# A change to a kernel

A Trainium2 kernel in raw Bass. Each change is traced through the code before it is run; then its result is given, and at the end why.

## The inputs

From the reference program:

~~~python
D_MODEL = 1024
BATCH = 1
SEQ = 512
DEPTH = 1
RET_HEADS = 4
RET_DK = 128
RET_DV = 256
RET_CHUNK = 128
ROPE_BASE = 10000.0
ATT_PATTERNS = ((128, 1), (512, 4), (2048, 16))
ATT_GROUPS = 3
ATT_HEADS_PER_GROUP = 4
ATT_HEADS = ATT_GROUPS * ATT_HEADS_PER_GROUP
ATT_DH = 128
ATT_QBLOCK = 128
REL_BUCKETS = 32
REL_MAX_EXACT = REL_BUCKETS // 2
REL_MAX_DIST = 2048
N_EXPERTS = 32
TOP_K = 4
D_EXPERT = D_MODEL
SWIGLU_LIMIT = 7.0
SWIGLU_ALPHA = 1.702
MOE_BLOCK = 128
EPS = 1e-6
GN_EPS = 1e-5
RET_QK_W = RET_HEADS * RET_DK
RET_V_W = RET_HEADS * RET_DV
ATT_W = ATT_HEADS * ATT_DH
ATT_OUT_W = ATT_HEADS_PER_GROUP * ATT_DH
IN_SPLITS = (RET_QK_W, RET_QK_W, RET_V_W, RET_V_W, ATT_W, ATT_W, ATT_W, D_MODEL, D_MODEL)
IN_W = 9728
MIX_WIDTH = D_MODEL
DA_HEADS = 4
DA_QK_DIM = 64
DA_V_DIM = 2 * DA_QK_DIM
DA_WIDTH = DA_HEADS * DA_V_DIM
GLA_HEADS = 4
GLA_V_DIM = 64
GLA_K_DIM = GLA_V_DIM // 2
GLA_WIDTH = GLA_HEADS * GLA_V_DIM
GLA_GATE_RANK = 16
GLA_GATE_NORM = 16.0
def setup_inputs(seed=0):
    out = dict(first_inputs(seed))
    for name, value in second_inputs(seed + 1).items():
        if name != "x":
            out[name + "_2"] = value
    for name, value in third_inputs(seed + 2).items():
        if name != "x":
            out[name + "_3"] = value
    return out
def setup_inputs(seed=0):
    import zlib
    import numpy as np
    out = dict(_drawn_inputs(seed))
    spreads = {}
    factors = {'b_mlp1': 5.074,
     'b_mlp2': 5.02,
     'rwkv_k_k_3': 6.966,
     'rwkv_ln_w_3': 8.0,
     'rwkv_ln_b_3': 8.0,
     'norm_final_3': 2.692}
    for name, (base, spread) in spreads.items():
        noise = np.random.default_rng([zlib.crc32(name.encode()), seed]).standard_normal(out[name].shape)
        drawn = base * np.exp(spread * noise) if base else spread * noise
        out[name] = jnp.asarray(drawn.astype(out[name].dtype))
    for name, factor in factors.items():
        out[name] = (out[name] * factor).astype(out[name].dtype)
    return out
~~~

## The kernel

This version passes the check below. Parts that the changes do not touch are left out, as marked.

~~~python
import math
from contextlib import ExitStack
from dataclasses import dataclass
from typing import Callable
import numpy as np
import concourse.bass as bass
from concourse import mybir
F32 = mybir.dt.float32
F32R = mybir.dt.float32r
I32 = mybir.dt.int32
ALU = mybir.AluOpType
ACT = mybir.ActivationFunctionType
AX = mybir.AxisListType.X
P = 128
D = 1024
S = 512
NT = S // P
# ... lines 18 to 23 left out
EXPERTS = 32
TOPK = 4
CAP = 128
# ... lines 27 to 54 left out
class Kit:
    def __init__(self, nc, ctx, A, out, stream):
# ... lines 57 to 59 left out
        self.hT = self.sb(ctx, "hT", [P, KD, S])
        self.ident = self.sb(ctx, "identity", [P, P])
        self.ones = self.sb(ctx, "ones", [P, P])
        self.ps = ctx.enter_context(nc.psum_tensor("psum", [P, 8, 512], F32))
        self.landed = [self.sem(f"slot{i}_landed") for i in range(RING)]
# ... lines 65 to 75 left out
        self.loads, self.loads_n = self.sem("loads"), 0
# ... lines 77 to 79 left out
    def sb(self, ctx, name, shape, dt=F32):
        return ctx.enter_context(self.nc.sbuf_tensor(name, shape, dt))
    def sem(self, name):
        sem = self.ctx.enter_context(self.nc.semaphore(name))
# ... lines 84 to 100 left out
    def load(self, eng, dst, src, **kw):
        eng.dma_start(dst, src, **kw).then_inc(self.loads, 16)
# ... lines 103 to 114 left out
    def slot(self, n, width=512):
# ... lines 116 to 136 left out
def linear(K, stage, kind, src, per_unit, act=None, dve=None, act_runs_ahead=2):
# ... lines 138 to 202 left out
class SplitAhead:
    def __init__(self, K, n):
        self.K, self.nc = K, K.nc
# ... lines 206 to 228 left out
    def make_low(self, po, n, place):
        raw, high, low = self.views(n, place)
        po.wait_ge(self.K.rounded, self.number(n, place))
        self.nc.gpsimd.tensor_tensor(low, raw, high.bitcast(F32), ALU.subtract).then_inc(self.K.split, 1)
# ... lines 233 to 238 left out
class SplitWeights(SplitAhead):
    def __init__(self, K, stage, last=None):
# ... lines 241 to 259 left out
    def used(self, ins, place):
# ... lines 261 to 288 left out
def linear_split(K, stage, kind, src, per_unit, act=None, dve=None, act_runs_ahead=2, paired=True, tiles=None,
                 after=None, guests=(), lead=None, parts=None, hold=False):
# ... lines 291 to 412 left out
        def scalar(sc, follow=None):
# ... lines 414 to 424 left out
        def vector(ve, follow=None):
# ... lines 426 to 468 left out
        self.K, self.vectors, self.at, r = K, vectors, {}, 0
# ... lines 470 to 481 left out
        K, r = self.K, self.n
# ... lines 483 to 487 left out
class Norm:
    def __init__(self, K, name, ctx, scale, shift, dst=None, pair=None, xn=None, junk=None):
        self.K, self.nc, self.scale, self.shift, self.dst, self.pair = K, K.nc, scale, shift, dst, pair
# ... lines 491 to 508 left out
    def dve_normed(self, ve):
# ... lines 510 to 513 left out
        nc.vector.tensor_scalar(ss[:, 0, :], ss[:, 0, :], 1.0 / D, EPS, ALU.mult, ALU.add).then_inc(self.var, 1)
# ... lines 515 to 528 left out
        bias = self.shift[:, k:k + 1] if self.shift is not None else 0.0
# ... lines 530 to 568 left out
class Modulation:
    def __init__(self, K, stage, ctx, c_cols, bias_cols, bias, gates, mods, gains, vector, sections, chunk, part_banks,
                 total_banks):
        self.K, self.nc, self.c, self.bias_cols, self.bias = K, K.nc, c_cols, bias_cols, bias
# ... lines 573 to 593 left out
    def act_begin(self, sc):
        self.nc.scalar.activation(self.cv, self.c, ACT.Sigmoid).then_inc(self.sig_done, 1)
    def dve_constants(self, ve):
        K, nc = self.K, self.nc
# ... lines 598 to 610 left out
        K, ahead = self.K, len(self.part_banks)
# ... lines 612 to 633 left out
    def dve_section(self, ve, i):
        K, nc, out, s = self.K, self.nc, self.total(i), self.sections[i]
# ... lines 636 to 642 left out
        nc.vector.tensor_tensor(self.diag[:, :, :], out.rearrange("p (k q) -> p k q", q=P),
                                K.ident[:, :].unsqueeze(1).to_broadcast([P, 4, P]), ALU.mult).then_inc(self.evac, 1)
# ... lines 645 to 648 left out
        bias = lambda sec: self.bias_cols[:, KD * (2 * i + sec % 3):KD * (2 * i + sec % 3) + KD]
# ... lines 650 to 658 left out
def enter(K, C, M, norm):
# ... lines 660 to 662 left out
    with nc.Block() as block:
        @block.sync
        def _(sp):
# ... lines 666 to 670 left out
            sp.nop().then_inc(norm.x_ready, 2 * NT)
# ... lines 672 to 689 left out
        def _(pe):
            pe.wait_ge(K.loads, K.loads_n)
# ... lines 692 to 713 left out
class Final:
    def __init__(self, K, name, ctx, gain):
        self.K, self.nc, self.gain = K, K.nc, gain
# ... lines 717 to 747 left out
    def dve_var(self, ve, t):
# ... lines 749 to 752 left out
        self.nc.vector.tensor_scalar(ss[:, t, 0:1], ss[:, t, 0:1], 1.0 / D, EPS, ALU.mult, ALU.add).then_inc(self.var, 1)
# ... lines 754 to 759 left out
def leave_and_enter(K, gain, C, key, C3, rows, dst, pair, xn, gb, bias, lam, M):
# ... lines 761 to 766 left out
    with ExitStack() as ctx:
# ... lines 768 to 770 left out
        with nc.Block() as block:
# ... lines 772 to 781 left out
            def _(sc):
# ... lines 783 to 797 left out
                for t in (1, 3):
                    nc.scalar.activation(K.x[:, t, :], N.xn[:, t, :], ACT.Copy, scale=r1[:, t:t + 1]).then_inc(residual, 1)
# ... lines 800 to 805 left out
            def _(ve):
# ... lines 807 to 814 left out
                nc.vector.tensor_scalar(s1[:, :], s1[:, :], 1.0 / D, EPS, ALU.mult, ALU.add).then_inc(var, 1)
# ... lines 816 to 821 left out
                nc.vector.tensor_scalar(s2[:, :], s2[:, :], 1.0 / D, EPS, ALU.mult, ALU.add).then_inc(var2, 1)
# ... lines 823 to 849 left out
def add_residual(K, stage, src, per_unit, gate=None, norm=None, final=None, guests=(), lead=None, parts=None):
    nc = K.nc
    tiles, after = K.sem(f"{stage}_tiles"), norm or final
# ... lines 853 to 904 left out
def retention(K, pair, retpair, spare, name, rel, hot, jobs):
# ... lines 906 to 912 left out
    with ExitStack() as ctx:
# ... lines 914 to 926 left out
        bias = BiasTables(K, name, ctx, rel, hot, jobs, AG * AH, 2,
                          [K.hT[:, a:a + 3, :].rearrange("p a n -> p (a n)") for a in (5, 2)])
        ps = K.ps
        with nc.Block() as block:
# ... lines 931 to 940 left out
            def _(pe):
# ... lines 942 to 955 left out
                for h in range(RH):
# ... lines 957 to 966 left out
                    else:
                        pe.wait_ge(K.loads, K.loads_n)
# ... lines 969 to 991 left out
            def _(sc):
# ... lines 993 to 997 left out
                for h in range(RH):
# ... lines 999 to 1018 left out
                    nc.scalar.activation(sg[:, :, :].rearrange("p t n -> p (t n)"),
                                         ps[:, 6:8, :].rearrange("p t n -> p (t n)"), ACT.Sigmoid).then_inc(g_done, 1)
# ... lines 1021 to 1028 left out
            def _(ve):
                def low_output(h):
                    ve.wait_ge(out_done, h + 1)
                    nc.vector.tensor_tensor(retpair[:, 1, 2 * h:2 * h + 2, :], ps[:, 2:4, :],
                                            retpair[:, 0, 2 * h:2 * h + 2, :].bitcast(F32), ALU.subtract).then_inc(low_done, 1)
                bias.dve_begin(ve)
                bias.dve_rows(ve)
                ve.wait_ge(K.loads, K.loads_n)
# ... lines 1037 to 1080 left out
class BiasTables:
    def __init__(self, K, name, ctx, rel, hot_dram, jobs, heads, bank, room):
        self.K, self.nc, self.rel, self.hot_dram, self.jobs, self.heads = K, K.nc, rel, hot_dram, jobs, heads
# ... lines 1084 to 1096 left out
    def sp_spread(self, sp):
# ... lines 1098 to 1105 left out
        for i, (_, _, w, step, base, table) in enumerate(self.jobs):
            src = self.scratch[i, base:base + P * (w - step)].rearrange("(p w) -> p w", w=w - step)
            sp.dma_start(table, src[:, 0:table.shape[1]]).then_inc(self.spread, 16)
# ... lines 1109 to 1124 left out
        self.K, self.nc, n_ = K, K.nc, lambda s: K.sem(f"b2_lam_{s}")
# ... lines 1126 to 1140 left out
        K, nc, gq, lv = self.K, self.nc, self.gq, self.lv
# ... lines 1142 to 1150 left out
        K, nc = self.K, self.nc
# ... lines 1152 to 1154 left out
def dilated(K, pair, attT, T0, T12, M):
# ... lines 1156 to 1161 left out
    scale = float(P) ** -0.5
    ps = K.ps
    with ExitStack() as ctx:
# ... lines 1165 to 1174 left out
        with nc.Block() as block:
# ... lines 1176 to 1253 left out
            def _(sc):
# ... lines 1255 to 1261 left out
                for h in range(AH):
# ... lines 1263 to 1283 left out
                    for c in range(4):
                        u = 4 * h + c
                        sc.wait_ge(maxed, u + 1)
                        nc.scalar.activation(s[:, u % 2, :], s[:, u % 2, :], ACT.Exp, bias=nm[:, u % 2:u % 2 + 1],
                                             scale=1.0, accum_out=l[:, u % 2:u % 2 + 1]).then_inc(softmax, 1)
# ... lines 1289 to 1340 left out
def route(K, wr, br, posm, gate, gsplit, units, tokens, h_rows):
# ... lines 1342 to 1344 left out
    exp_in, exp_out, loads0, counted = K.sem("rt_expin"), K.sem("rt_expout"), K.loads_n, K.sem("rt_counted")
# ... lines 1346 to 1348 left out
    unit_e, unit_f, unit_at, unit_last = units
    h_bank = lambda t: K.ps[:, 4 + 2 * (t % 2):6 + 2 * (t % 2), :]
    E = EXPERTS
    with ExitStack() as ctx:
# ... lines 1353 to 1373 left out
        with nc.Block() as block:
# ... lines 1375 to 1387 left out
            def _(pe):
                pe.wait_ge(K.loads, loads0 + 80)
# ... lines 1390 to 1416 left out
                nc.tensor.matmul(listing, K.ones[:, :], spread[:, :, :], start=True, stop=True).then_inc(listed, 1)
# ... lines 1418 to 1429 left out
            def _(ve):
                nc.vector.tensor_reduce(sums[:, :], K.ident[:, :].rearrange("p (g e) -> p e g", g=4), AX, ALU.add)\
                    .then_inc(sums_made, 1)
                ve.wait_ge(K.loads, loads0 + 80)
# ... lines 1434 to 1445 left out
                for t in range(NT):
                    K.dve_link(nc.vector.tensor_tensor_scan(cnt[:, :], K.ones[:, 0:E], same[:, t, :],
# ... lines 1448 to 1451 left out
                nc.vector.tensor_tensor(lg[:, :, :], lg[:, :, :], m8[:, :, 0:1].to_broadcast([P, NT, E]),
                                        ALU.subtract).then_inc(masked, 1)
# ... lines 1454 to 1461 left out
                K.dve_link(nc.vector.tensor_tensor(g, g, ssum[:, :].unsqueeze(2).to_broadcast([P, NT, E]), ALU.mult))
                K.dve_link(nc.vector.tensor_copy(gsplit[:, :, 0, :], g))
                nc.vector.tensor_tensor(gsplit[:, :, 1, :], g, gsplit[:, :, 0, :].bitcast(F32), ALU.subtract)
# ... lines 1465 to 1469 left out
                K.dve_link(nc.vector.tensor_scalar(posm[:, :, 0:E], posm[:, :, 0:E], 1.0, None, ALU.subtract))
                for far in range(spans):
                    h = held[:, :].rearrange("p (e b) -> p e b", b=spans)[:, :, far]
                    K.dve_link(nc.vector.tensor_scalar(h, K.ps[:, 2, 0:E], float(CAP * (far + 1)), None, ALU.is_gt))
                K.dve_link(nc.vector.tensor_tensor_scan(rank[:, :], K.ones[:, 0:E * spans], held[:, :], -1.0,
                                                        ALU.mult, ALU.add))
                K.dve_link(nc.vector.scalar_tensor_tensor(hit[:, :], rank[:, :], place[:, 0:1], held[:, :], ALU.is_equal,
                                                          ALU.mult))
                K.dve_link(nc.vector.tensor_tensor(lst[:, :, :], hit[:, :].unsqueeze(1).to_broadcast([P, 2, E * spans]),
                                                   code[:, :, :], ALU.mult))
                K.dve_link(nc.vector.tensor_reduce(found[:, :], lst[:, :, :], AX, ALU.add))
                nc.vector.tensor_tensor(spread[:, :, :], K.ident[:, 0:SPILLS].unsqueeze(1).to_broadcast([P, 2, SPILLS]),
                                        found[:, :].unsqueeze(2).to_broadcast([P, 2, SPILLS]), ALU.mult)\
                    .then_inc(found_done, 1)
                K.dve_link(nc.vector.memset(unit_f[:, EXPERTS:], 0.0))
                K.dve_link(nc.vector.memset(unit_at[:, :], 0.0))
                K.dve_link(nc.vector.tensor_copy(unit_f[:, 0:EXPERTS], number[:, :]))
                ve.wait_ge(listed, 1)
                K.dve_link(nc.vector.tensor_copy(unit_f[:, EXPERTS:EXPERTS + SPILLS], listing[:, 0, :]))
                K.dve_link(nc.vector.tensor_copy(unit_at[:, EXPERTS:EXPERTS + SPILLS], listing[:, 1, :]))
                K.dve_link(nc.vector.tensor_copy(unit_e[:, :], unit_f[:, :]))
                K.dve_link(nc.vector.tensor_scalar(unit_last[:, :], rank[:, E * spans - 1:], float(EXPERTS), None,
                                                   ALU.add))
# ... lines 1493 to 1498 stand in the diff
        n_ = lambda s: K.sem(f"moe_{s}")
        self.used, self.high, self.low = n_("used"), n_("high"), n_("low")
        self.picked, self.placed, self.read, self.staged = n_("picked"), n_("placed"), n_("read"), n_("staged")
        self.esel = n_("esel")
        self.gathered, self.scattered = K.moe_gathered, K.moe_scattered
        self.x_turned, self.xe_high, self.xe = n_("x_turned"), n_("xe_high"), n_("xe")
        self.clamped, self.sig, self.act_done = n_("clamped"), n_("sig"), n_("act_done")
# ... lines 1506 to 1515 left out
    def act_high(self, sc, u, j):
        chunk = j // 2
        sc.wait_ge(self.landed[self.ring_slot(chunk)], u * 32 + 16 * (chunk // RING + 1))
        sc.wait_ge(self.used, u * PER + (j - HALVES + 1))
# ... lines 1520 to 1523 left out
    def dve_low(self, ve, u, j):
        ve.wait_ge(self.high, u * PER + (j + 1))
        self.nc.vector.tensor_tensor(self.B["low"][:, j % HALVES, :], self.raw(j),
                                     self.B["high"][:, j % HALVES, :].bitcast(F32), ALU.subtract).then_inc(self.low, 1)
    def wait_low(self, eng, u, j):
        eng.wait_ge(self.low, u * PER + (j + 1))
    def split(self, part, eng, u, js, ahead):
        for j in js:
            if j < PER:
                part(eng, u, j)
            elif ahead:
                part(eng, u + 1, j - PER)
    def dve_pick(self, ve, v, first=False):
        nc, B = self.nc, self.B
        e = ve.value_load(B["unit_e"][0:1, bass.ds(v, 1)], min_val=0, max_val=EXPERTS - 1)
        if not first:
            ve.wait_ge(self.placed, v)
        at, pos = B["unit_at"][:, bass.ds(v, 1)], B["ps_posm"][:, :, bass.ds(e, 1)]
        nc.vector.tensor_copy(B["gcol"][:, :, 2:4], B["ps_gate"][:, :, :, bass.ds(e, 1)].rearrange("p t s a -> p t (s a)"))
        nc.vector.scalar_tensor_tensor(B["gcol"][:, :, 0:1], pos, at, B["from_end"].unsqueeze(2), ALU.subtract, ALU.subtract)
        nc.vector.scalar_tensor_tensor(B["pick"][:, :, :], pos.to_broadcast([P, NT, CAP]), at,
                                       B["iota"].unsqueeze(1).to_broadcast([P, NT, CAP]), ALU.subtract, ALU.is_equal)\
            .then_inc(self.picked, 1)
    def dve_stage(self, ve, v, first=False):
        nc, B = self.nc, self.B
        ve.wait_ge(self.placed, v + 1)
        if not first:
            ve.wait_ge(self.kept, v)
        nc.vector.tensor_scalar(B["source"][:, :], B["ps_place"][:, 0:1], -1.0, None, ALU.mult)
        nc.vector.tensor_reduce(B["gate_u"][:, bass.ds(v, 1)], B["ps_place"][:, 2:4], AX, ALU.add)\
# ... lines 1554 to 1561 stand in the diff
        flat = lambda part: B["xe"][:, part, :, :].rearrange("p k n -> p (k n)")
        self.nc.vector.tensor_tensor(flat(1), self.K.ps[:, 4:6, :].rearrange("p a n -> p (a n)"),
                                     flat(0).bitcast(F32), ALU.subtract).then_inc(self.xe, 1)
    def dve_y(self, ve, u, m):
        B = self.B
        if m == 0:
            ve.wait_ge(self.scattered, u * 16 + 16)
        ve.wait_ge(self.used, u * PER + (PER - 1 + m))
        self.nc.vector.scalar_tensor_tensor(B["ye"][:, m * 512:(m + 1) * 512], self.K.ps[:, 6 + m, :],
                                            B["gate_u"][:, bass.ds(u, 1)], B["gates_f"][:, m * 512:(m + 1) * 512],
                                            ALU.mult, ALU.mult).then_inc(self.y_ready, 1)
    def dve_unit(self, ve, u, ahead=True):
        nc, B = self.nc, self.B
        def low(*js):
            self.split(self.dve_low, ve, u, js, ahead)
        def low_of_turned(c):
            ve.wait_ge(self.aT_high, u * 4 + (c + 1))
            out = B["aT"][:, :, 2 * c:2 * c + 2, :]
            nc.vector.tensor_tensor(out[:, 1, :, :].rearrange("p a b -> p (a b)"), self.K.ps[:, 3, 0:256],
# ... lines 1581 to 1598 stand in the diff
        multiply(0)
        if ahead:
            self.dve_stage(ve, u + 1)
        low(10)
# ... lines 1603 to 1632 left out
    def pool_gather(self, po, v, first=False):
# ... lines 1634 to 1637 left out
        self.nc.gpsimd.indirect_dma_start(self.B["xg"][:, :], None, self.B["h_rows"],
                                          bass.IndirectOffsetOnAxis(ap=self.B["source"][:, 0:1], axis=0))\
            .then_inc(self.gathered, 16)
    def pool_keep(self, po, u):
# ... lines 1642 to 1644 left out
        self.nc.gpsimd.tensor_copy(self.B["rows"][:, :], self.B["source"][:, :]).then_inc(self.kept, 1)
# ... lines 1646 to 1650 left out
    def pool_scatter(self, po, u):
# ... lines 1652 to 1654 left out
        self.nc.gpsimd.indirect_dma_start(self.B["y_rows"],
                                          bass.IndirectOffsetOnAxis(ap=self.B["target"][:, 0:1], axis=0),
# ... lines 1657 to 1665 left out
        self.nc.scalar.activation(self.B["xe"][:, 0, :, :].rearrange("p k n -> p (k n)"),
                                  self.K.ps[:, 4:6, :].rearrange("p a n -> p (a n)"), ACT.Copy).then_inc(self.xe_high, 1)
    def act_unit(self, sc, u, ahead=True):
        nc, B = self.nc, self.B
# ... lines 1670 to 1678 stand in the diff
            nc.scalar.activation(B["aT"][:, 0, 2 * c:2 * c + 2, :].rearrange("p a b -> p (a b)"),
                                 self.K.ps[:, 3, 0:256], ACT.Copy).then_inc(self.aT_high, 1)
        high(6, 7, 8, 9)
# ... lines 1682 to 1696 left out
    def pe_place(self, pe, v, first=False):
        nc, B = self.nc, self.B
        out = B["ps_place"]
# ... lines 1700 to 1702 left out
        nc.tensor.matmul(out, B["eye"][:, :], B["slot_base"][:, :], start=True, stop=False)
        for t in range(NT):
            ins = nc.tensor.matmul(out, B["pick"][:, t, :], B["gcol"][:, t, :], start=False, stop=(t == NT - 1))
# ... lines 1706 to 1712 left out
    def pe_unit(self, pe, u, ahead=True):
        nc, ps, B = self.nc, self.K.ps, self.B
        def turn(c):
            pe.wait_ge(self.act_done, u * 4 + (c + 5))
# ... lines 1717 to 1721 left out
        def product(out, lhs, j, k0, started):
            pe.wait_ge(self.high, u * PER + (j + 1))
# ... lines 1724 to 1729 left out
            for k in range(2):
                ins = nc.tensor.matmul(out, lhs[:, 0, k0 + k, :], low[:, k, :], start=False, stop=(k0 + k == KD - 1))
            ins.then_inc(self.used, 1)
# ... lines 1733 to 1739 stand in the diff
            if c:
                turn(c - 1)
            if c == 0 and ahead:
# ... lines 1743 to 1754 left out
def expert_source(A, e, chunk):
    return A["w_experts"][bass.ds(e, 1), chunk].rearrange("e p n -> p (e n)")
def mixture(K, posm, gate, gsplit, units, rows, gates_f):
    nc, A, ring = K.nc, K.A, K.stream
    first, last = ring.span["moe"]
    unit_e, unit_f, unit_at, unit_last = units
    h_rows, y_rows = rows
    assert last - first == RING and 12 % RING == 0 and PER % HALVES == 0 and PER % 6 == 0
    loads0, after = K.loads_n, SplitAhead(K, last)
    with ExitStack() as ctx:
# ... lines 1765 to 1785 stand in the diff
        y_complete = K.sem("moe_y_complete")
        pair = lambda t: K.ps[:, 6 * ((t + 1) % 2):6 * ((t + 1) % 2) + 2, :]
        with nc.Block() as block:
            @block.sync
            def _(sp):
# ... lines 1791 to 1797 stand in the diff
                    X.wait_low(sp, u, 2 * chunk + 1)
                    sp.dma_start(K.ring[:, X.ring_slot(chunk), :], expert_source(A, e, (chunk + RING) % 12))\
                        .then_inc(X.landed[X.ring_slot(chunk)], 16)
                n1 = sp.value_load(unit_last[0:1, 0:1], min_val=EXPERTS - 1, max_val=EXPERTS + SPILLS - 1)
# ... lines 1802 to 1805 left out
                with sp.Fori(0, n1) as u:
                    e = sp.value_load(unit_e[0:1, bass.ds(u, 1)], min_val=0, max_val=EXPERTS - 1)
                    for chunk in range(RING):
                        refill(u, e, chunk)
                    e = sp.value_load(unit_e[0:1, bass.ds(u + 1, 1)], min_val=0, max_val=EXPERTS - 1)
                    for chunk in range(RING, 12):
                        refill(u, e, chunk)
                e = sp.value_load(unit_e[0:1, bass.ds(n1, 1)], min_val=0, max_val=EXPERTS - 1)
# ... lines 1814 to 1817 left out
                    K.issue(sp, n)
                sp.wait_ge(X.scattered, n1 * 16 + 32)
                sp.sem_inc(y_complete, 1)
                sp.wait_ge(y_complete, 1)
# ... lines 1822 to 1837 stand in the diff
                X.dve_esel(ve, 0)
                X.dve_pick(ve, 0, True)
                nc.vector.tensor_tensor(b2[:, :], b2[:, :], gates_f[0:EXPERTS, :], ALU.mult).then_inc(b2_ready, 1)
# ... lines 1841 to 1849 stand in the diff
                    ve.wait_ge(bias_done, t + 1)
                    x = K.x[:, t, :]
                    nc.vector.tensor_tensor(x, pair(t).rearrange("p a n -> p (a n)"), x, ALU.add).then_inc(y_started, 1)
                X.dve_xe_low(ve, 0)
# ... lines 1854 to 1858 left out
            def _(po):
                n1 = po.value_load(unit_last[0:1, 0:1], min_val=EXPERTS - 1, max_val=EXPERTS + SPILLS - 1)
                X.pool_gather(po, 0, True)
                po.nop().then_inc(X.aimed, 1)
                po.wait_ge(X.y_stored, 16 * (NT + 1))
                nc.gpsimd.indirect_dma_start(y_rows, bass.IndirectOffsetOnAxis(ap=B["target"][:, 0:1], axis=0),
# ... lines 1865 to 1870 left out
            def _(sc):
                n1 = sc.value_load(unit_last[0:1, 0:1], min_val=EXPERTS - 1, max_val=EXPERTS + SPILLS - 1)
                for j in range(HALVES):
                    X.act_first_high(sc, j)
# ... lines 1875 to 1882 stand in the diff
                X.act_unit(sc, n1, ahead=False)
                after.high_ahead(sc)
            @block.tensor
            def _(pe):
                n1 = pe.value_load(unit_last[0:1, 0:1], min_val=EXPERTS - 1, max_val=EXPERTS + SPILLS - 1)
                pe.nop().then_inc(X.a_turned, 4)
                pe.nop().then_inc(K.chunk_used, RING)
                for t in range(NT):
                    ins = nc.tensor.transpose(K.ps[0:EXPERTS, 3, t * P:(t + 1) * P], gate[:, t, 0:EXPERTS],
# ... lines 1892 to 1897 left out
                for t in range(NT):
                    if t >= 2:
                        pe.wait_ge(y_started, t - 1)
                    for m in range(2):
                        ins = nc.tensor.matmul(pair(t)[:, m, :], gT[:, t * P:(t + 1) * P], b2[:, m * 512:(m + 1) * 512],
# ... lines 1903 to 1909 stand in the diff
                X.pe_unit(pe, n1, ahead=False)
def block1(K):
    nc, A = K.nc, K.A
    with ExitStack() as ctx:
        gates = K.sb(ctx, "b1_gates", [P, 2, D])
# ... lines 1915 to 1921 left out
        with nc.sbuf_tensor("b1_merged", [P, KD, S], F32) as merged:
            with nc.sbuf_tensor("b1_pair", [P, 2, KD, S], F32R) as pair, ExitStack() as mid:
                with ExitStack() as entry:
# ... lines 1925 to 1927 left out
                    enter(K, C, M, Norm(K, "b1_norm", entry, mods[:, 0, :], mods[:, 1, :], K.hT, pair))
# ... lines 1929 to 1953 left out
            with ExitStack() as leave:
                add_residual(K, "w_o", merged, 2, gate=gates[:, 0, :],
                             norm=Norm(K, "b1_norm2", leave, mods[:, 2, :], mods[:, 3, :], K.hT))
# ... lines 1957 to 1998 left out
DH, DQK, DV = 4, 64, 128
# ... lines 2000 to 2025 left out
def group_norm(K, name, view, groups, width, eps, centre=False):
# ... lines 2027 to 2050 left out
def turn_tiles(K, name, sources, dests, scale=None):
# ... lines 2052 to 2069 left out
def diff_attention(K, name, qT, kT, v, TB, neg_lam, a_out, ss, M, G):
    nc, ps = K.nc, K.ps
# ... lines 2072 to 2076 left out
    with ExitStack() as ctx:
# ... lines 2078 to 2085 left out
        with nc.Block() as block:
# ... lines 2087 to 2130 left out
            def _(sc):
                def soften(u):
                    b, n = u % 2, (u % NT + 1) * P
                    sc.wait_ge(maxed, u + 1)
                    for m in range(2):
                        nc.scalar.activation(s[:, b, m, 0:n], s[:, b, m, 0:n], ACT.Exp, bias=nm[:, b, m:m + 1],
                                             scale=1.0, accum_out=l[:, b, m:m + 1]).then_inc(softmax, 1)
# ... lines 2138 to 2190 left out
        self.K = K
        sb = lambda name, shape: ctx.enter_context(K.nc.sbuf_tensor(f"tail_{name}", shape, F32, side="right"))
# ... lines 2193 to 2198 left out
        K, A = self.K, self.K.A
# ... lines 2200 to 2208 left out
def rest_projections(K, pair, rest, glrT, qk, qkT, gq):
    nc, ps = K.nc, K.ps
# ... lines 2211 to 2215 left out
    with ExitStack() as ctx:
# ... lines 2217 to 2221 left out
        with nc.Block() as block:
# ... lines 2223 to 2253 left out
            def _(sc):
# ... lines 2255 to 2269 left out
                for i in range(2 * DH):
                    sc.wait_ge(turned, i + 1)
                    nc.scalar.activation(qkT[:, i // DH, i % DH, :], ps[:, turn_bank[i], :], ACT.Identity,
                                         scale=gq if i < DH else 1.0, bias=0.0).then_inc(copied, 1)
# ... lines 2274 to 2291 left out
def mixture_tail(K, G, glrT, qk, rest, ss, pool_scale, mixedT):
    nc, ps = K.nc, K.ps
    zdone, absd, ln_in, lndone, la_ready, cum, sub, expd, decd, qk_ready, turned, qkT_ready, scored, masked = (
        K.sem(f"gla_{n}") for n in "z abs ln_in ln la cum sub exp dec qk turned qkT scored masked".split())
# ... lines 2296 to 2304 left out
    with ExitStack() as ctx:
# ... lines 2306 to 2319 left out
        with nc.Block() as block:
            @block.tensor
            def _(pe):
                pe.wait_ge(K.loads, K.loads_n)
# ... lines 2324 to 2405 left out
            def _(sc):
                nc.scalar.activation(flat(gate), flat(gr), ACT.Sigmoid).then_inc(gated, 1)
# ... lines 2408 to 2410 left out
                nc.scalar.activation(flat(az), flat(az), ACT.Exp, scale=-1.0).then_inc(ln_in, 1)
# ... lines 2412 to 2417 left out
                nc.scalar.activation(flat(en), ps[:, 1, :], ACT.Exp, scale=-1.0).then_inc(expd, 1)
# ... lines 2419 to 2436 left out
            def _(ve):
                nc.vector.tensor_scalar(ms[:, :], ss[:, :, :].rearrange("p t h -> p (t h)"), 1.0 / DV, EPS, ALU.mult,
                                        ALU.add).then_inc(a_var, 1)
                ve.wait_ge(K.loads, K.loads_n)
# ... lines 2441 to 2460 left out
                nc.vector.tensor_tensor(flat(el), ps[:, 2, :], flat(z), ALU.subtract).then_inc(sub, 1)
# ... lines 2462 to 2521 left out
def block2(K):
    nc, A = K.nc, K.A
    with ExitStack() as ctx:
        K.later = Later(K, K.later_ctx)
# ... lines 2526 to 2530 left out
        with ExitStack() as mix:
# ... lines 2532 to 2544 left out
            with nc.sbuf_tensor("b2_pair", [P, 2, KD, S], F32R) as pair:
# ... lines 2546 to 2562 left out
        pair = K.pair = K.pair_ctx.enter_context(nc.sbuf_tensor("pair", [P, 2, KD, S], F32R, side="right"))
# ... lines 2564 to 2566 left out
        with nc.sbuf_tensor("b2_ffT", [P, FFN_T, S], F32) as ffT, ExitStack() as leave:
            up = swiglu_up(K, "b2_up", leave, pair, ffT)
# ... lines 2569 to 2573 left out
HD = 64
# ... lines 2575 to 2577 left out
RW_T = 4
RW_H = 8
CT = P // RWKV_C
# ... lines 2581 to 2596 left out
class Prepare:
    def __init__(self, K, ctx, keep, feat, col):
        self.K, self.nc, self.feat, self.col = K, K.nc, feat, col
# ... lines 2600 to 2602 left out
        self.summed, self.clamped, self.root, self.inverse, self.spread, self.unit = (
            n_(s) for s in ("summed", "clamped", "root", "inverse", "spread", "unit"))
# ... lines 2605 to 2643 left out
    def pe_w(self, pe, w2):
        pe.wait_ge(self.tanhd, 1)
        for c in range(RW_T):
            if c == 3:
                pe.wait_ge(self.clamped, 1)
# ... lines 2649 to 2675 left out
    def act_root(self, sc):
        sc.wait_ge(self.clamped, 1)
        self.nc.scalar.activation(self.rn, self.rn, ACT.Sqrt).then_inc(self.root, 1)
    def act_sigmoids(self, sc):
        nc = self.nc
        nc.scalar.activation(self.sgT[:, :], self.feat[:, 13, :], ACT.Sigmoid)
        for c in range(RW_T):
            sc.wait_ge(self.w_done, c + 1)
            nc.scalar.activation(self.ld[:, c, :], self.bank(c), ACT.Sigmoid, bias=self.one("w0", c)).then_inc(self.w_sig, 1)
        for c in range(RW_T):
            sc.wait_ge(self.a_done, c + 1)
            nc.scalar.activation(self.a[:, c, :], self.bank(c), ACT.Sigmoid, bias=self.one("a0", c)).then_inc(self.a_sig, 1)
# ... lines 2688 to 2690 left out
    def act_exps(self, sc, c):
        sc.wait_ge(self.scanned, c + 1)
        self.nc.scalar.activation(self.ld[:, c, :], self.a[:, c, :], ACT.Exp, scale=DECAY_SCALE).then_inc(self.grown, 1)
        sc.wait_ge(self.grown, c + 1)
        self.nc.scalar.activation(self.a[:, c, :], self.a[:, c, :], ACT.Exp, scale=-DECAY_SCALE).then_inc(self.shrunk, 1)
    def dve_begin(self, ve):
        K, nc = self.K, self.nc
        nc.vector.memset(self.hsel[:, 2:32], 0.0).then_inc(self.padded, 1)
        nc.vector.tensor_scalar(self.omk[:, :], self.col("k_a", RW_T), -1.0, 1.0, ALU.mult, ALU.add)
    def dve_clamp(self, ve):
        ve.wait_ge(self.summed, 1)
        self.nc.vector.tensor_scalar(self.rn, self.K.ps[:, 4, :], 1e-24, None, ALU.max).then_inc(self.clamped, 1)
# ... lines 2703 to 2741 left out
def forget_sums(K, fcols, neg_f, R):
    nc, ps, A = K.nc, K.ps, K.A
    absd, expd, lnd, spread, summed, loaded = (K.sem(f"ff_{n}") for n in "abs exp ln spread sum loaded".split())
    with ExitStack() as ctx:
# ... lines 2746 to 2750 left out
        with nc.Block() as block:
# ... lines 2752 to 2758 left out
            def _(ve):
# ... lines 2760 to 2769 left out
                nc.vector.tensor_copy(lfb[:, :, :, :].rearrange("p t h n -> p (t h) n"),
                                      fcols[:, :, :].rearrange("p t h -> p (t h)").unsqueeze(2)
                                      .to_broadcast([P, NT * 4, P])).then_inc(spread, 1)
# ... lines 2773 to 2777 left out
            def _(sc):
                R.act_begin(sc)
                sc.wait_ge(absd, 1)
                nc.scalar.activation(az[:, :, :], az[:, :, :], ACT.Exp, scale=-1.0).then_inc(expd, 1)
# ... lines 2782 to 2800 left out
def causal_attention(K, qkT, v, neg_f, y, R):
    nc, ps, A = K.nc, K.ps, K.A
# ... lines 2803 to 2805 left out
    with ExitStack() as ctx:
# ... lines 2807 to 2812 left out
        with nc.Block() as block:
# ... lines 2814 to 2856 left out
            def _(sc):
                def soften(u):
                    n, b = (u % NT + 1) * P, u % 2
                    sc.wait_ge(maxed, u + 1)
                    for m in range(2):
                        nc.scalar.activation(s[:, b, m, 0:n], s[:, b, m, 0:n], ACT.Exp, bias=nm[:, b, m:m + 1],
                                             scale=1.0, accum_out=l[:, u % 4, m:m + 1]).then_inc(softmax, 1)
# ... lines 2864 to 2879 left out
            def _(ve):
                def soften(u):
# ... lines 2882 to 2895 left out
                    nc.vector.tensor_tensor(s[:, b, :, i * P:n], s[:, b, :, i * P:n],
                                            mask[:, :].unsqueeze(1).to_broadcast([P, 2, P]), ALU.add).then_inc(diag, 1)
# ... lines 2898 to 2900 left out
                ve.wait_ge(K.loads, K.loads_n)
# ... lines 2902 to 2941 left out
def rwkv_scan(K, feat, beta, decay_end, vtok, y):
    nc, ps, A = K.nc, K.ps, K.A
# ... lines 2944 to 2948 left out
    loads0 = K.loads_n
# ... lines 2950 to 2956 left out
    with ExitStack() as ctx:
# ... lines 2958 to 2961 left out
        R = K.sb(ctx, "rs_R", [P, NT, H, P])
        tok = K.sb(ctx, "rs_tokb", [P, NT, 2, 512])
        st = K.sb(ctx, "rs_st", [P, 2, RW_T, HD])
        abT, T, TT, X = (K.hT[:, 2 * i:2 * i + 2, :].rearrange("p a (b n) -> p (a b) n", n=C) for i in range(4))
# ... lines 2966 to 2970 left out
        eye = id2[:, :].unsqueeze(1).unsqueeze(1).to_broadcast([P, CT, RW_T, HD])
# ... lines 2972 to 2977 left out
        with nc.Block() as block:
# ... lines 2979 to 3153 left out
            def _(ve):
                ve.wait_ge(K.loads, loads0 + 32)
# ... lines 3156 to 3169 left out
                nc.vector.tensor_tensor(TT, ident, TT, ALU.subtract).then_inc(t_new, 1)
# ... lines 3171 to 3192 left out
                for t in range(NT):
                    ve.wait_ge(corr_done, NT)
                    r = rho[:, :, t * P:(t + 1) * P].rearrange("p c (a n) -> p c a n", n=C)
                    nc.vector.tensor_tensor(r, r, ps[:, 0:4, t * P:(t + 1) * P].rearrange("p a (c n) -> p c a n", n=C),
                                            ALU.subtract).then_inc(rt_ready, 1)
                for t in range(NT):
                    ve.wait_ge(g_done, 2 * (t // 2) + 2)
                    nc.vector.tensor_tensor(G[:, t * CT:(t + 1) * CT, :, :], eye,
                                            ps[:, 4:8, (t % 2) * 256:(t % 2) * 256 + 256]
                                            .rearrange("p a (c d) -> p a c d", d=HD), ALU.subtract).then_inc(g_ready, 1)
# ... lines 3203 to 3212 left out
def rwkv_finish(K, y, ya, R, col, out):
    nc, ps, A = K.nc, K.ps, K.A
# ... lines 3215 to 3221 left out
    with ExitStack() as ctx:
# ... lines 3223 to 3228 left out
        with nc.Block() as block:
# ... lines 3230 to 3280 left out
            def _(ve):
                def centre(h):
                    K.dve_link(nc.vector.tensor_reduce(mean[:, h, :], part(y, h), AX, ALU.add))
                    K.dve_link(nc.vector.tensor_scalar(mean[:, h, :], mean[:, h, :], 1.0 / HD, None, ALU.mult))
                    nc.vector.tensor_tensor(part(y, h), part(y, h), spread(mean, h), ALU.subtract).then_inc(centred, 1)
# ... lines 3286 to 3310 left out
def conv_up(K, stage, ctx, pair, cw, ffT):
# ... lines 3312 to 3314 left out
    copied, conv, sig, made = (K.sem(f"cu_{n}") for n in "copied conv sig made".split())
# ... lines 3316 to 3329 left out
    def scalar(sc, follow):
        for j in range(units + 1):
# ... lines 3332 to 3334 left out
            for i in range(4):
# ... lines 3336 to 3344 left out
                if j and i == 3:
# ... lines 3346 to 3348 left out
                    nc.scalar.activation(sg, c[:, 0:2, :], ACT.Sigmoid).then_inc(sig, 1)
    def vector(ve, follow):
        K.dve_link(nc.vector.memset(u[:, :, :, 0:2], 0.0))
        for j in range(units):
# ... lines 3353 to 3370 left out
            ve.wait_ge(sig, j + 1)
# ... lines 3372 to 3376 left out
def block3(K):
    nc, A = K.nc, K.A
    with ExitStack() as ctx:
# ... lines 3380 to 3403 left out
        with ExitStack() as ffn:
# ... lines 3405 to 3407 left out
            with ExitStack() as leave:
                add_residual(K, "b3_out", K.hT, 2, gate=gates[:, 0, :],
                             norm=Norm(K, "b3_norm2", leave, mods[:, 2, :], mods[:, 3, :], K.hT, pair), guests=taps)
            ffT = K.sb(ffn, "b3_ffT", [P, FFN_T, S])
            n = 2 * FFN_T
            up = conv_up(K, "b3_up", ffn, pair, lambda j: taps[j // 2].cols[:, (j % 2) * n:(j % 2 + 1) * n], ffT)
            add_residual(K, "b3_down", ffT, 6, gate=gates[:, 1, :],
                         final=Final(K, "b3_final", ffn, A["norm_final_3"]), lead=up, parts=parts_in(pair))
def t5_bucket(dist, max_dist):
    exact = 16
    d = np.maximum(dist, 1).astype(np.float32)
    large = exact + (np.log(d / np.float32(exact)) / np.float32(math.log(max_dist / exact)) * np.float32(16))\
        .astype(np.int32)
    return np.where(dist < exact, dist, np.minimum(large, 31))
# ... lines 3422 to 3427 left out
def shape_constants():
    c = {"k_ident": np.eye(P, dtype=np.float32)}
# ... lines 3430 to 3440 left out
    dist = np.stack([128 * t + f - p for t in range(NT)], 1)
    c["k_decay"] = np.stack([np.where(dist >= 0, np.exp(np.maximum(dist, 0) * g), 0.0) * RDK ** -0.5 for g in log_g],
# ... lines 3443 to 3449 left out
    c["k_before"] = (p < f).astype(np.float32)
    spans = S // CAP - 1
    ids = np.stack([np.repeat(np.arange(EXPERTS), spans), np.tile(CAP * (1 + np.arange(spans)), EXPERTS)])
    c["k_spans"] = np.broadcast_to(ids.astype(np.float32), (P, 2, EXPERTS * spans)).copy()
# ... lines 3454 to 3460 stand in the diff
    same = p // GC == f // GC
    c["k_gla_tri"] = np.stack([same & (p <= f), same], 1).astype(np.float32)
    c["k_gla_heads"] = (p // GDK == np.arange(GH * GDV)[None, :] // GDV).astype(np.float32)
    bands = []
    for win in WINDOWS:
        inside = (f - p >= 0) & (f - p < win)
        eye = (p == f).astype(np.float32)
        head = inside / np.minimum(f + 1, win).astype(np.float32) - eye
        before = ((f + P - p) < win) / np.float32(win)
        bands.append(np.stack([head, inside / np.float32(win) - eye, before], 1))
    c["k_pool"] = np.stack(bands, 1).astype(np.float32)
    c["k_upto"] = (p <= f).astype(np.float32)
    c["k_future"] = np.where(f > p, np.float32(NEG), np.float32(0.0)).astype(np.float32)
# ... lines 3474 to 3480 left out
    wide = np.stack([joins(1), chunk & (p < f), chunk & (p <= f)] + [joins(n).T for n in LEVELS] +
# ... lines 3482 to 3484 left out
def expert_layout(w1, b1, w2):
    w1 = w1[0].reshape(EXPERTS, 2, 4, P, 4, 256, 2).transpose(0, 4, 1, 3, 2, 6, 5).reshape(EXPERTS, 8, P, SLOT)
    w2 = w2[0].reshape(EXPERTS, 4, 2, P, 2, 512).transpose(0, 1, 3, 4, 2, 5).reshape(EXPERTS, 4, P, SLOT)
    b1 = b1[0].reshape(EXPERTS, 4, 256, 2).transpose(0, 1, 3, 2).reshape(EXPERTS, 2 * D)
    return {"w_experts": np.concatenate([w1, w2], 1), "b_experts": b1}
# ... lines 3490 to 3496 left out
        K = Kit(nc, ctx, A, out, stream)
# ... lines 3498 to 3501 left out
_OUT = (1, S, D)
# ... lines 3503 to 3527 left out
~~~

## The check

Each version is built for the chip and then run in the instruction-level simulator with its race detector on. The run must end, and the outputs must be finite and agree with the reference within bounds. A version can fail by a data race, a semaphore race, a deadlock, NaN or inf, wrong values, a read of memory that it has not written, or a refusal by the build. The simulator fills memory that was never written with NaN and refuses most reads of bytes that still belong to an earlier tile.

## Change 1, to the kernel above

~~~diff
--- before.py
+++ after.py
@@ -1493,6 +1493,8 @@
 HALVES = 6
 PER = 2 * 12
 ROWS = S + P
+LIMIT, ALPHA = 7.0, 1.702
+SIG_LIMIT = 1.0 / (1.0 + math.exp(-ALPHA * LIMIT))
 class Experts:
     def __init__(self, K, bufs):
         self.K, self.nc, self.B = K, K.nc, bufs
@@ -1554,8 +1556,8 @@
             .then_inc(self.staged, 1)
     def dve_esel(self, ve, v):
         B = self.B
-        self.nc.vector.tensor_scalar(B["esel"][:, :], B["ps_row"].to_broadcast([64, CAP]),
-                                     B["unit_f"][0:64, bass.ds(v, 1)], None, ALU.is_equal).then_inc(self.esel, 1)
+        self.nc.vector.tensor_scalar(B["esel"][:, :], B["ps_row"].to_broadcast([P, CAP]),
+                                     B["unit_f"][:, bass.ds(v, 1)], None, ALU.is_equal).then_inc(self.esel, 1)
     def dve_xe_low(self, ve, v):
         B = self.B
         ve.wait_ge(self.xe_high, v + 1)
@@ -1581,18 +1583,17 @@
                                     out[:, 0, :, :].rearrange("p a b -> p (a b)").bitcast(F32), ALU.subtract)\
                 .then_inc(self.aT, 1)
         def clamp(c):
-            up = self.K.ps[:, c % 2, :]
             ve.wait_ge(self.used, u * PER + (4 * c + 4))
-            nc.vector.tensor_scalar(B["glu"][:, c % 2, :], up[:, 0:256], 7.0, None, ALU.min).then_inc(self.clamped, 1)
-            nc.vector.tensor_scalar(up[:, 256:512], up[:, 256:512], 7.0, -7.0, ALU.min, ALU.max).then_inc(self.clamped, 1)
-            ve.wait_ge(self.clamped, u * 12 + (3 * c + 8))
-            nc.vector.scalar_tensor_tensor(B["lin"][:, c % 2, :], up[:, 256:512], 1.0, B["glu"][:, c % 2, :],
-                                           ALU.add, ALU.mult).then_inc(self.clamped, 1)
+            nc.vector.tensor_scalar(B["lin"][:, c % 2, :], self.K.ps[:, c % 2, 256:512], 1.0 + LIMIT, 1.0 - LIMIT,
+                                    ALU.min, ALU.max).then_inc(self.clamped, 1)
         def multiply(c):
             ve.wait_ge(self.sig, u * 4 + (c + 1))
-            ve.wait_ge(self.clamped, u * 12 + (3 * c + 9))
-            nc.vector.tensor_tensor(B["a"][:, c % 2, :], B["lin"][:, c % 2, :], B["sig"][:, c % 2, :], ALU.mult)\
-                .then_inc(self.act_done, 1)
+            ve.wait_ge(self.clamped, u * 8 + (2 * c + 1))
+            nc.vector.scalar_tensor_tensor(B["glu"][:, c % 2, :], B["sig"][:, c % 2, :], SIG_LIMIT, B["lin"][:, c % 2, :],
+                                           ALU.min, ALU.mult).then_inc(self.clamped, 1)
+            ve.wait_ge(self.clamped, u * 8 + (2 * c + 2))
+            nc.vector.scalar_tensor_tensor(B["a"][:, c % 2, :], self.K.ps[:, c % 2, 0:256], LIMIT, B["glu"][:, c % 2, :],
+                                           ALU.min, ALU.mult).then_inc(self.act_done, 1)
         low(6, 7, 8)
         clamp(0)
         low(9)
@@ -1670,9 +1671,9 @@
         def high(*js):
             self.split(self.act_high, sc, u, js, ahead)
         def sigmoid(c):
-            sc.wait_ge(self.clamped, u * 12 + (3 * c + 7))
+            sc.wait_ge(self.clamped, u * 8 + (2 * c + 1))
             sc.wait_ge(self.act_done, u * 4 + (c + 3))
-            nc.scalar.activation(B["sig"][:, c % 2, :], B["glu"][:, c % 2, :], ACT.Sigmoid, scale=1.702)\
+            nc.scalar.activation(B["sig"][:, c % 2, :], self.K.ps[:, c % 2, 0:256], ACT.Sigmoid, scale=ALPHA)\
                 .then_inc(self.sig, 1)
         def turned(c):
             sc.wait_ge(self.a_turned, u * 4 + (c + 5))
@@ -1733,7 +1734,7 @@
         pe.wait_ge(self.xe, u + 1)
         pe.wait_ge(self.esel, u + 1)
         for c in range(4):
-            pe.wait_ge(self.clamped, u * 12 + (3 * c + 3))
+            pe.wait_ge(self.act_done, u * 4 + (c + 3))
             nc.tensor.matmul(ps[:, c % 2, :], B["esel"][:, :], B["b1"][:, c * 512:(c + 1) * 512], start=True, stop=False)
             for i in range(4):
                 product(ps[:, c % 2, :], B["xe"], 4 * c + i, 2 * i, True)
@@ -1765,21 +1766,22 @@
         sb = lambda name, shape, dt=F32: K.sb(ctx, f"moe_{name}", shape, dt)
         lane = lambda i: K.hT[:, i, :].rearrange("p (b n) -> p b n", b=2)
         iota, from_end, slots = sb("iota", [P, CAP]), sb("from_end", [P, NT]), sb("slots", [P, 8])
-        b1raw, b2, gT = K.hT[0:64, 0:4, :].rearrange("p a n -> p (a n)"), sb("b2", [EXPERTS, D]), sb("gT", [EXPERTS, S])
+        b1raw, b2, gT = K.hT[:, 0:4, :].rearrange("p (a l) n -> p a (l n)", l=1), sb("b2", [EXPERTS, D]), sb("gT", [EXPERTS, S])
         table = K.ps[:, 2, :]
         B = {"ps_posm": table[:, 0:NT * EXPERTS].rearrange("p (t e) -> p t e", e=EXPERTS),
              "ps_gate": table[:, 128:384].rearrange("p (t s e) -> p t s e", s=2, e=EXPERTS),
-             "ps_row": K.ps[0:64, 2, 384:385], "ps_place": table[:, 388:392], "from_end": from_end[:, :],
+             "ps_row": table[:, 384:385], "ps_place": table[:, 388:392], "from_end": from_end[:, :],
              "unit_e": unit_e, "unit_f": unit_f, "unit_at": unit_at, "gates_f": gates_f,
              "h_rows": h_rows, "y_rows": y_rows, "iota": iota[:, :],
              "sig": lane(4), "glu": lane(5), "lin": lane(6), "a": lane(7),
-             "b1": sb("b1", [64, 2 * D], F32R), "eye": sb("eye", [P, P], F32R), "slot_base": sb("slot_base", [P, 4], F32R),
+             "b1": sb("b1", [P, 2 * D], F32R), "eye": sb("eye", [P, P], F32R), "slot_base": sb("slot_base", [P, 4], F32R),
              "gate_u": sb("gate_u", [P, EXPERTS + SPILLS + 1]), "gcol": sb("gcol", [P, NT, 4], F32R),
-             "pick": sb("pick", [P, NT, CAP], F32R), "esel": sb("esel", [64, CAP], F32R), "source": sb("source", [P, 1], I32),
+             "pick": sb("pick", [P, NT, CAP], F32R), "esel": sb("esel", [P, CAP], F32R), "source": sb("source", [P, 1], I32),
              "rows": sb("rows", [P, 1], I32), "target": sb("target", [P, 1], I32), "xg": sb("xg", [P, D]), "xe": sb("xe", [P, 2, KD, CAP], F32R),
              "aT": sb("aT", [P, 2, KD, CAP], F32R), "ye": sb("ye", [P, D]),
              "high": sb("high", [P, HALVES, HALF], F32R), "low": sb("low", [P, HALVES, HALF], F32R)}
         X = Experts(K, B)
+        b1_part = lambda i: B["b1"][:, :].rearrange("p (a n) -> p a n", n=512)[:, :, 256 * i:256 * i + 256]
         made, b1_high, b1_ready = K.sem("moe_made"), K.sem("moe_b1_high"), K.sem("moe_b1_ready")
         gate_turned, gate_copied, b2_ready = K.sem("moe_gate_turned"), K.sem("moe_gate_copied"), K.sem("moe_b2_ready")
         bias_done, y_started = K.sem("moe_bias_done"), K.sem("moe_y_started")
@@ -1791,7 +1793,7 @@
                 K.load(sp, iota[:, :], A["k_iota"])
                 K.load(sp, from_end[:, :], A["k_from_end"])
                 K.load(sp, slots[:, :], A["k_slots"])
-                for i in range(2):
+                for i in range(4):
                     K.load(sp, K.hT[32 * i:32 * i + 32, 0:4, :].rearrange("p a n -> p (a n)"), A["b_experts"])
                 K.load(sp, b2[:, :], A["b_mlp2"][0])
                 def refill(u, e, chunk):
@@ -1822,16 +1824,15 @@
             @block.vector
             def _(ve):
                 n1 = ve.value_load(unit_last[0:1, 0:1], min_val=EXPERTS - 1, max_val=EXPERTS + SPILLS - 1)
-                ve.wait_ge(K.loads, loads0 + 96)
+                ve.wait_ge(K.loads, loads0 + 128)
                 nc.vector.tensor_copy(B["gcol"][:, :, 0:2], slots[:, 1:3].unsqueeze(1).to_broadcast([P, NT, 2]))
                 nc.vector.tensor_copy(B["ps_posm"], posm[:, :, 0:EXPERTS])
                 nc.vector.tensor_copy(B["ps_gate"], gsplit[:, :, :, :].bitcast(F32))
-                nc.vector.tensor_copy(B["ps_row"], slots[0:64, 5:6])
+                nc.vector.tensor_copy(B["ps_row"], slots[:, 5:6])
                 nc.vector.tensor_copy(B["slot_base"][:, :], slots[:, 0:4])
                 nc.vector.tensor_scalar(B["target"][:, :], slots[:, 0:1], -1.0, None, ALU.mult)
                 nc.vector.tensor_copy(B["eye"][:, :], K.ident[:, :]).then_inc(made, 1)
                 ve.wait_ge(made, 1)
-                ve.nop().then_inc(X.clamped, 6)
                 ve.nop().then_inc(X.act_done, 4)
                 ve.nop().then_inc(X.aT, 4)
                 ve.nop().then_inc(X.y_ready, 2)
@@ -1841,9 +1842,11 @@
                 ve.wait_ge(gate_turned, 1)
                 nc.vector.tensor_copy(gT[:, :], K.ps[0:EXPERTS, 3, :]).then_inc(gate_copied, 1)
                 X.dve_stage(ve, 0, True)
-                ve.wait_ge(b1_high, 1)
-                nc.vector.tensor_tensor(B["b1"][32:64, :], b1raw[32:64, :], B["b1"][32:64, :].bitcast(F32), ALU.subtract)\
+                ve.wait_ge(b1_high, 2)
+                nc.vector.tensor_tensor(b1_part(0)[32:64], b1raw[32:64, :, 0:256], b1_part(0)[32:64].bitcast(F32), ALU.subtract)\
                     .then_inc(b1_ready, 1)
+                nc.vector.scalar_tensor_tensor(b1_part(1)[32:64], b1raw[32:64, :, 256:512], 1.0,
+                                               b1_part(1)[32:64].bitcast(F32), ALU.add, ALU.subtract).then_inc(b1_ready, 1)
                 for j in range(HALVES):
                     X.dve_low(ve, 0, j)
                 for t in range(NT):
@@ -1875,8 +1878,10 @@
                 for chunk in range(RING):
                     K.wait_chunk(sc, first + chunk)
                     sc.nop().then_inc(X.landed[X.ring_slot(chunk)], 16)
-                sc.wait_ge(K.loads, loads0 + 96)
-                nc.scalar.activation(B["b1"][:, :], b1raw, ACT.Copy).then_inc(b1_high, 1)
+                sc.wait_ge(K.loads, loads0 + 128)
+                nc.scalar.activation(b1_part(0), b1raw[:, :, 0:256], ACT.Copy).then_inc(b1_high, 1)
+                nc.scalar.activation(b1_part(1), b1raw[:, :, 256:512], ACT.Identity, scale=1.0, bias=K.ones[:, 0:1])\
+                    .then_inc(b1_high, 1)
                 X.act_xe(sc, 0)
                 with sc.Fori(0, n1) as u:
                     X.act_unit(sc, u)
@@ -1903,7 +1908,7 @@
                                                start=True, stop=True)
                     ins.then_inc(bias_done, 1)
                 X.pe_x_turn(pe, 0)
-                pe.wait_ge(b1_ready, 1)
+                pe.wait_ge(b1_ready, 2)
                 pe.wait_ge(y_started, NT)
                 with pe.Fori(0, n1) as u:
                     X.pe_unit(pe, u)
@@ -3454,7 +3459,7 @@
     c["k_iota"] = np.broadcast_to(np.arange(CAP, dtype=np.float32), (P, CAP)).copy()
     tok, slot = np.arange(S).reshape(NT, P).T, np.arange(P)
     c["k_from_end"] = (tok - S).astype(np.float32)
-    c["k_slots"] = np.stack([-S - slot, 0 * slot, 0 * slot, 0 * slot, 0 * slot, slot % EXPERTS, 0 * slot, 0 * slot], 1)\
+    c["k_slots"] = np.stack([-S - slot, 0 * slot, 0 * slot, 0 * slot, 0 * slot, np.where(slot < 2 * EXPERTS, slot % EXPERTS, -1), 0 * slot, 0 * slot], 1)\
         .astype(np.float32)
     q = np.arange(640)
     c["k_hot2"] = hot_rows(511 - q, 511 - q >= 0, 128)
~~~

### Trace

1. The hunks, in order.
- New constants `LIMIT`, `ALPHA`, `SIG_LIMIT`.
- `dve_esel`: `esel`, `ps_row` and `unit_f` go from 64 to 128 partitions.
- `clamp` and `multiply`: `clamped` gets 2 increments per chunk; new reads of PSUM banks `c % 2`; the in-place PSUM write is dropped; `glu` is now written in `multiply`.
- `sigmoid`: reads `ps[:, c % 2, 0:256]` directly; new wait value.
- `pe_unit`: the bank reuse wait moves from `clamped` to `act_done`.
- `mixture` buffers: `b1raw` becomes [128, 4, 512]; `b1`, `esel`, `ps_row` grow to 128 partitions; new view `b1_part`.
- Sync: 4 loads of `b_experts`; waits on `loads` go to `loads0 + 128`.
- Vector prologue: `ps_row` copy over 128 rows; the pre-increment of `clamped` by 6 is removed.
- `b1_high` and `b1_ready` each count 2.
- `k_slots` column 5 becomes -1 for slots 64 and up.

2. Load count. iota, from_end, slots, four bias loads and b2 make 8 DMAs, 8 × 16 = 128. The old count was 6 × 16 = 96, matching the old constant. The wait equals the full total. The loads fill `hT` partitions 0..127, lanes 0:4, so every row that `b1raw` now covers is written before `sc.wait_ge(K.loads, loads0 + 128)` passes. Other waits on `loads` in this block, if any, lie in lines left out.

3. Bias layout. `expert_layout` gives `b1` as (4, 2, 256) per expert: each 512 chunk holds 256 gate columns, then 256 linear columns. `"p (a l) n -> p a (l n)", l=1` yields [128, 4, 512]. `b1_part(1)` is columns 256:512 of each chunk, the linear half, and receives raw + 1 through `bias=K.ones[:, 0:1]`, an SBUF pointer operand over 128 partitions. Rows 32:64 then become (raw + 1) − high for part 1 and raw − high for part 0. Both vector ops follow `ve.wait_ge(b1_high, 2)`, write disjoint columns, and have both SBUF inputs starting at partition 32. PE waits `b1_ready` ≥ 2, the full count.

4. Selection. Is the +1 added once? `ps_row` holds `slot % 32` for slots 0..63 and −1 above. `unit_f` holds expert numbers or 0.0, so rows 64..127 of `esel` are 0. Expert e selects rows e (high, includes +1) and e + 32 (remainder). Rows 64..127 of `b1` are finite and multiplied by 0. `unit_f[:, EXPERTS:]` is memset and copied on all partitions in `route`; the shape of `number` is left out. The sum is raw + 1, once.

5. Arithmetic. Old: a = (clip(up, −7, 7) + 1) · min(g, 7) · sigmoid(1.702 · min(g, 7)). New: lin = clip(up + 1, −6, 8), the same value. Sigmoid is monotone, so min(sigmoid(1.702 g), `SIG_LIMIT`) equals sigmoid(1.702 · min(g, 7)). Then a = min(g, 7) · that · lin. The values agree. Each new op has one PSUM input at most and an SBUF output.

6. `clamped` values. The printed order is `clamp(0)`, `low(9)`, `multiply(0)`; the rest of `dve_unit` is left out. Old waits tell the old counting: 6 + 12u + 3c + 3 = 12u + 3c + 9 after `clamp(c)`, which fits any interleaving, since `multiply` did not increment `clamped`. New values assume strict alternation: `clamp(c)` brings 8u + 2c + 1, the first op of `multiply(c)` brings 8u + 2c + 2. For u = 0, c = 0: 1, then 2. For u = 1, c = 3: 15, then 16. If the hidden order ran `clamp(1)` before `multiply(0)` the count would shift; the printed lines place `multiply(0)` straight after `low(9)`, so alternation holds at c = 0, and `clamp(c)` needs `used` ≥ 4c + 4, which suits alternation later. All increments come from the Vector engine.

7. PSUM bank sharing between ScalarE and VectorE. The Trainium skill, PSUM — Partial Sum Buffer, states that two engines on one bank and quadrant collide, reads included. Per chunk: `clamp(c)` reads the bank; `sigmoid(c)` waits `clamped` ≥ 2c + 1, after it; `multiply(c)` waits `sig` ≥ c + 1 before its PSUM read. The three reads form a chain. PE's writes finish before `clamp(c)` through `used` ≥ 4c + 4, and ScalarE inherits that through `clamped`. No overlap on the bank.

8. Bank reuse by PE. `act_done` starts at 4; `multiply(c)` of unit u brings it to 4u + c + 5. PE waits 4u + c + 3, the value of `multiply(c − 2)`, the last reader of the same bank. u = 0, c = 0 and 1: waits 3 and 4, met by the pre-increment; c = 2: waits 5, `multiply(0)`. u = 1, c = 0: waits 7, `multiply(2)` of unit 0, bank 0. That op follows `sigmoid` and `clamp` of its chunk by semaphore. Waits for 3 against a jump to 4 already stand in `sigmoid`, and one increment alone meets that value. A cycle? PE chunk c + 2 needs `multiply(c)`, which needs `sigmoid(c)`; `turn(c)` already waits on `multiply(c)` at the end of chunk c + 1, earlier in PE's stream. The new wait is therefore met when reached.

9. Removed pre-increment. The waits resting on it were PE's `3c + 3`, `3c + 7`, `3c + 8`, `3c + 9`, all rewritten. The old PE wait also ordered PE after `ve.wait_ge(made, 1)`; the `act_done` pre-increment follows the same wait.

10. Same-engine hazards on `lin` and `glu`. The Trainium skill, VectorE: DVE Perf Modes, warns that a read after write on this engine needs a semaphore. `lin` to the first op: wait 2c + 1. `glu` to the second op: wait 2c + 2. Write after read of `lin`: `clamp(c + 2)` waits on `used`, raised by PE after `act_done` of `multiply(c)`, which followed the `lin` read through `clamped`. Overwrite of `glu` in `multiply(c + 2)`: waits `sig` of c + 2, which waited `act_done` ≥ 4u + c + 5. Overwrite of `sig`: the same wait covers it, as the `sig` reader precedes the `act_done` increment by `clamped`.

11. Overwrite of `a`. `multiply(c + 2)` rewrites `a[c % 2]`, read by `turn(c)`. `turn(c)` sits in PE's stream before chunk c + 2's matmuls, whose `used` gates `clamp(c + 2)`; matmuls complete in program order per the Trainium skill, TensorE: Matmul & The Clock Gate. Unchanged by the diff.

12. Space. `b1` and `esel` keep their bytes per partition. The loads into `hT` rows 64..127 overwrite data that `route` read in an earlier block, as rows 0..63 were; lanes 4..7 are untouched.

13. Weighing. No certain fault was found. The riskiest new access is ScalarE's read of PSUM bank `c % 2`, closed on one side by `sc.wait_ge(self.clamped, u * 8 + (2 * c + 1))` and on the other by `pe.wait_ge(self.act_done, u * 4 + (c + 3))`. The remaining risk is the unprinted order of `clamp` and `multiply` for c ≥ 1. The version is expected to pass.

Verdict before the run: it passes the check (chance of passing: 77 in 100).

### Result

The version passed the check.

## Why change 1 passed

A near version failed with a data race:

~~~text
PsumBankConflict: PSUM bank conflict (core 0): Activation READ(psum) and the earlier DVE READ(psum) both use PSUM bank 0, partitions 0-31, and nothing orders them: the earlier instruction is DVE instruction #382 and engine Activation is only synchronized with DVE instructions through #375.
[cut]
~~~

From that version to this one:

~~~diff
--- before.py
+++ after.py
@@ -1672,5 +1672,5 @@
             self.split(self.act_high, sc, u, js, ahead)
         def sigmoid(c):
-            sc.wait_ge(self.used, u * PER + (4 * c + 4))
+            sc.wait_ge(self.clamped, u * 8 + (2 * c + 1))
             sc.wait_ge(self.act_done, u * 4 + (c + 3))
             nc.scalar.activation(B["sig"][:, c % 2, :], self.K.ps[:, c % 2, 0:256], ACT.Sigmoid, scale=ALPHA)\
~~~

The riskiest new access is ScalarE's read of `self.K.ps[:, c % 2, 0:256]` in `sigmoid`. Before the change ScalarE read `B["glu"]` in SBUF. Now it shares bank `c % 2` with VectorE, whose `clamp(c)` reads columns `256:512`.

The deciding rule comes from the Trainium skill, PSUM — Partial Sum Buffer: two engines on one bank and quadrant collide, read against read and on disjoint columns included. The message agrees.

The line that keeps the rule is `sc.wait_ge(self.clamped, u * 8 + (2 * c + 1))`. With `clamp` and `multiply` alternating, that value is the increment attached to `clamp(c)`: 1 for u = 0, c = 0.

The near version waited `self.used` at `u * PER + (4 * c + 4)`, the same value `clamp` waits on. That orders ScalarE after the matmuls only, so both engines are released together onto bank 0. The message reports an Activation read against DVE instruction #382, with Activation synchronized only through #375. The pair is likely `sigmoid` and `clamp` of an even chunk.

VectorE's later read in `multiply` follows `ve.wait_ge(self.sig, u * 4 + (c + 1))`, and PE's rewrite follows `act_done`. The simulator pass settles nothing about the chip (not run).

The trace in hindsight. Step 7 decided it: it named the read-against-read rule and the `clamped` wait, the very line the near version lacked.



Steps 6 and 13 rested on the left-out order of `clamp` and `multiply` for c ≥ 1; the pass settles that the `u * 8` values fit it in the simulator. Step 4 rested on the unprinted shape of `number`, and step 2 on left-out waits on `loads`; the pass settles both for the check. Step 11 relied on the unprinted body of `turn`; step 8 used only its printed wait on `act_done` and its printed place in the loop.

To carry over. When a ScalarE operand moves from SBUF into a PSUM bank that VectorE also reads, check that a wait orders the two reads, here ScalarE's on the increment of VectorE's read in `clamp` and VectorE's on `sig` in `multiply`, and that they are not merely both behind the matmul's; disjoint columns of one bank and quadrant do not separate the two engines.
